# A change to a kernel

A Trainium2 kernel in Tile. Each change is traced through the code before it is run; then its result is given, and at the end why.

## The inputs

From the reference program:

~~~python
D_MODEL = 1024
BATCH = 1
SEQ = 1024
DEPTH = 2
N_MIXERS = 2
CONV_WIDTH = 31
HGRN_HEADS = 8
HGRN_DK = D_MODEL // HGRN_HEADS
HGRN_DV = D_MODEL // HGRN_HEADS
FORGET_DIM = HGRN_HEADS * HGRN_DK
CHUNK = 64
D_FF = 4 * D_MODEL
N_CONV_LAYERS = (DEPTH + 1) // 2
N_HGRN_LAYERS = DEPTH // 2
EPS = 1e-6
kernel_name = "hybrid_conformer_hgrn2_adaln_encoder"
_drawn_inputs = setup_inputs
def setup_inputs(seed: int = 0) -> dict:
    key = jax.random.key(seed)
    ks = jax.random.split(key, 20)
    f32 = jnp.float32
    D = D_MODEL
    def nrm(k, shape, scale):
        return jax.random.normal(k, shape, f32) * scale
    return {
        "x": nrm(ks[0], (BATCH, SEQ, D), 1.0),
        "c": nrm(ks[1], (BATCH, D), 1.0),
        "norm1_g": 1.0 + nrm(ks[2], (DEPTH, D), 0.05),
        "norm2_g": 1.0 + nrm(ks[3], (DEPTH, D), 0.05),
        "ada_w": nrm(ks[4], (DEPTH, D, 6 * D), 0.5 * D ** -0.5),
        "ada_b": nrm(ks[5], (DEPTH, 6 * D), 0.01),
        "mlp_w1": nrm(ks[6], (DEPTH, D, D_FF), D ** -0.5),
        "mlp_w2": nrm(ks[7], (DEPTH, D_FF, D), D_FF ** -0.5),
        "conv_w_in": nrm(ks[8], (N_CONV_LAYERS, D, 2 * D), D ** -0.5),
        "conv_dw_w": nrm(ks[9], (N_CONV_LAYERS, CONV_WIDTH, D), CONV_WIDTH ** -0.5),
        "conv_dw_b": nrm(ks[10], (N_CONV_LAYERS, D), 0.01),
        "conv_ln_g": 1.0 + nrm(ks[11], (N_CONV_LAYERS, D), 0.05),
        "conv_ln_b": nrm(ks[12], (N_CONV_LAYERS, D), 0.01),
        "conv_w_out": nrm(ks[13], (N_CONV_LAYERS, D, D), D ** -0.5),
        "hgrn_w_in": nrm(ks[14], (N_HGRN_LAYERS, D, 5 * D), D ** -0.5),
        "hgrn_lb_logits": nrm(ks[15], (DEPTH, FORGET_DIM), 0.5),
        "hgrn_gn_g": 1.0 + nrm(ks[16], (N_HGRN_LAYERS, D), 0.05),
        "hgrn_w_out": nrm(ks[17], (N_HGRN_LAYERS, D, D), D ** -0.5),
        "final_g": 1.0 + nrm(ks[18], (D,), 0.05),
    }
def setup_inputs(seed=0):
    import zlib
    import numpy as np
    out = dict(_drawn_inputs(seed))
    spreads = {}
    factors = {'norm1_g': 3.638,
     'conv_dw_b': 8.0,
     'conv_ln_g': 4.896,
     'conv_ln_b': 8.0,
     'hgrn_lb_logits': 6.935,
     'hgrn_gn_g': 6.413}
    for name, (base, spread) in spreads.items():
        noise = np.random.default_rng([zlib.crc32(name.encode()), seed]).standard_normal(out[name].shape)
        drawn = base * np.exp(spread * noise) if base else spread * noise
        out[name] = __import__('jax').numpy.asarray(drawn.astype(out[name].dtype))
    for name, factor in factors.items():
        out[name] = (out[name] * factor).astype(out[name].dtype)
    return out
~~~

## The kernel

This version passes the check below. Parts that the changes do not touch are left out, as marked.

~~~python
import itertools
import concourse.bass as bass
import numpy as np
from concourse import mybir
F32 = mybir.dt.float32
F32R = mybir.dt.float32r
U8 = mybir.dt.uint8
I32 = mybir.dt.int32
AF = mybir.ActivationFunctionType
ALU = mybir.AluOpType
P = 128
D = 1024
T = 1024
NB = D // P
H = 512
# ... lines 16 to 22 left out
LEVELS = [1, 2, 4, 8, 16, 32, 64]
GATES = [[], [0], [], [1], [], [2], [], [3], [4, 5, 6, 7]]
QUOTA = [5] + [17] * 7 + [5, 10, 10, 10, 10, 10, 13]
NORM = 3
VSPLIT = 72
AT = [(1, 0, 8), (2, 0, 5), (2, 0, 6)]
DN = 202
DV = 172
NWIN = 3
G = 256
NG = D // G
PASS = [range(0, 5), range(5, 8)]
KEPT = [3, 4]
# ... lines 36 to 49 stand in the diff
SN = [(2, 1), (2, 2), (2, 4)]
SQ = [(1, 1), (1, 2), (1, 4)]
KEEP = 3
QT = 256
AW = 8
PW = [("co", 3), ("co", 4)]
_VECS = [("c", 8), ("norm1_g", 16), ("norm2_g", 16), ("conv_dw_b", 8), ("conv_ln_g", 8), ("conv_ln_b", 8),
         ("hgrn_lb_logits", 16), ("hgrn_gn_g", 8), ("final_g", 8)]
VOFF = {}
_o = 0
# ... lines 60 to 63 left out
class K:
    def __init__(self, tc, ins, out):
        self.tc, self.nc, self.ins, self.out = tc, tc.nc, ins, out
        self.uid = self.ndg = 0
        self.pin = self.pins = False
        self.turn = {"acc": 0, "aux": 0}
        self.pq = self.kept = None
    def nm(self, s):
        self.uid += 1
        return f"{s}_{self.uid}"
    def t512(self, s="t"):
        return self.tp.tile([P, H], F32, tag="t", name=self.nm(s))
    def bank(self, tag):
        self.turn[tag] = (self.turn[tag] + 1) % 4
        pool = self.pq if self.pq is not None and self.turn[tag] == 3 else self.pp
        return pool.tile([P, H], F32, tag=tag, name=self.nm(tag))
    def acc(self):
        return self.bank("acc")
    def aux(self):
        return self.bank("aux")
    def plan(self):
# ... lines 85 to 89 left out
        def out(key, w):
            for b in range(NB):
                L.append(((key, b), [col(w, b)], "std" if b >= NB - KEEP else "spill"))
            for b in range(NB - KEEP - 1, -1, -1):
                L.append(((key, b, "again"), [], "again"))
        w_in = w_in.rearrange("(k p) (h n) -> p k h n", p=P, h=2)
        for ps in range(len(PASS)):
            for g in range(NG):
                for k in range(0, NB, 2):
                    L.append((("ci", ps, g, k // 2), [w_in[:, k + i, :, g * G:(g + 1) * G] for i in range(2)], "whole"))
        out("co", i["conv_w_out"][0])
        for l in range(2):
            if l == 1:
                hw = i["hgrn_w_in"][0]
                for h in range(NH + 1):
                    for part in (1, 2, 0):
                        if h < NH:
                            L.append((("hi", h, part), [col(hw, part * NB + h)], "std"))
                    for k in range(2 if h < NH and h % 2 == 0 else 0):
                        c = 3 * D + h * P
                        L.append((("hv", h, k), [rows(hw[k * H:(k + 1) * H, c:c + 2 * P])], "std"))
                    for g in GATES[h]:
                        L.append((("hi", g, 4), [col(hw, 4 * NB + g)], "std"))
                out("ho", i["hgrn_w_out"][0])
            w1 = i["mlp_w1"][l]
            for p in range(NPAIR):
                c = slice(2 * p * P, (2 * p + 2) * P)
                L.append((("w1", l, p), [rows(w1[k * KH * P:(k + 1) * KH * P, c]) for k in range(2)], "pair"))
        self.wlist = L
        self.windex = {e[0]: j for j, e in enumerate(L)}
        self.extra = {("co", b): ("sp", "a") for b in (3, 4)}
        self.wnext = self.fnext = 0
        self.raws = {}
        self.wready = {}
        self.wdram = {}
    def raw(self):
        return self.wp.tile([P, 1024], F32, tag="raw", name=self.nm("raw"), bufs=4)
    def fetch(self, upto):
        while self.fnext <= min(upto, len(self.wlist) - 1):
            key, aps, kind = self.wlist[self.fnext]
            self.raws[key] = []
            if kind == "whole":
                raw = self.raw()
                for i, ap in enumerate(aps):
                    self.nc.sync.dma_start(out=raw[:, self.hs(i)].rearrange("p (h n) -> p h n", h=2), in_=ap)
                self.raws[key].append(raw)
                self.fnext += 1
                continue
            for ap in aps:
                raw = self.raw()
                self.nc.sync.dma_start(out=raw.rearrange("p (k n) -> p k n", n=ap.shape[-1]), in_=ap)
                self.raws[key].append(raw)
            self.fnext += 1
    def prep(self, upto):
# ... lines 144 to 149 stand in the diff
                                "pair": self.prep_pair}[kind](key, aps, raws, kind)
            self.wnext += 1
    def wtiles(self, key):
        pool, tag = self.extra.get(key, ("wp", "w"))
        bufs = {} if key in self.extra else {"bufs": 6}
        return [getattr(self, pool).tile([P, 1024], F32R, tag=tag, name=self.nm(t), **bufs) for t in ("wh", "wl")]
    def prep_std(self, key, aps, raws, kind):
        nc = self.nc
        raw = raws[0]
        n = aps[0].shape[-1]
        wh, wl = self.wtiles(key)
        nc.scalar.copy(out=wh, in_=raw)
        eng = nc.gpsimd if key in PW else nc.vector
        eng.tensor_tensor(out=wl, in0=raw, in1=wh.bitcast(F32), op=ALU.subtract)
        if kind == "whole":
            return wh, wl
        if kind == "spill":
            self.wdram[key] = [self.dp.tile([P, 1024], F32, tag=t, name=t) for t in (self.nm("wd"), self.nm("wd"))]
            for d, w in zip(self.wdram[key], (wh, wl)):
                nc.sync.dma_start(out=d, in_=w.bitcast(F32))
        return [(wh[:, k * n:(k + 1) * n], wl[:, k * n:(k + 1) * n]) for k in range(1024 // n)]
    def prep_again(self, key, aps, raws, kind):
        w = self.wtiles(key)
# ... lines 173 to 204 stand in the diff
        return self.wready[key]
    def mm3(self, ps, w, cols, acts, among=None):
        n = len(acts)
        for k in range(n):
            hi, lo = acts[k][:, 0], acts[k][:, 1]
            wh, wl = (t[:, cols] for t in w[k])
            if among and k in among:
                among[k]()
            m = self.nc.tensor.matmul(ps, wh, hi, start=(k == 0), stop=False)
            if among and k in among:
                self.tc.keep_in_program_order(m)
            self.nc.tensor.matmul(ps, wh, lo, start=False, stop=False)
            self.nc.tensor.matmul(ps, wl, hi, start=False, stop=(k == n - 1))
    def mm3_paced(self, ps, w, acts, swap=False):
        n = len(acts)
        for k in range(n):
            hi, lo = acts[k] if swap else (acts[k][:, 0], acts[k][:, 1])
            wh, wl = w[k]
            for i, (a, b) in enumerate(((wh, hi), (wh, lo), (wl, hi))):
                m = self.nc.tensor.matmul(ps, a, b, start=(k == 0 and i == 0), stop=(k == n - 1 and i == 2))
                if self.pin or self.pins and k + i == 0:
                    self.tc.keep_in_program_order(m)
                    self.pin = False
                yield
    def split(self, dst, src, eng=None):
        self.nc.scalar.copy(out=dst[:, 0], in_=src)
        return (eng or self.nc.vector).tensor_tensor(out=dst[:, 1], in0=src, in1=dst[:, 0].bitcast(F32),
                                                     op=ALU.subtract)
    def setup(self):
# ... lines 234 to 247 left out
        self.AB = cp.tile([P, 2, 2, NB], F32, name="AB")
        self.cond = cp.tile([P, NB], F32, name="cond")
# ... lines 250 to 252 left out
    def V(self, name, layer=0):
        o = VOFF[name] + layer * NB
        return self.vec[:, o:o + NB]
    def setup_late(self):
        nc, sp = self.nc, self.sp
# ... lines 258 to 262 left out
        raw = None
        for i in range(n + 2):
            if i % 4 == 0:
                raw = self.raw()
                w = min(4, n + 2 - i) * G
                nc.sync.dma_start(out=raw[:, 0:w], in_=self.ins["dft"][:, i * G:i * G + w])
            src = raw[:, i % 4 * G:i % 4 * G + (G if i < n else DV)]
            hi, lo = (self.F[i][:, e].rearrange("p c f -> p (c f)") if i < n else self.Gm[:, e, i - n] for e in range(2))
            nc.scalar.copy(out=hi, in_=src)
            nc.vector.tensor_tensor(out=lo, in0=src, in1=hi.bitcast(F32), op=ALU.subtract)
        self.W = sp.tile([P, 2, D], F32, name="W")
# ... lines 274 to 281 left out
    def load_masks(self):
        nc = self.nc
        self.masks = self.sp.tile([P, len(LEVELS), P], U8, name="masks", bufs=1)
        st = self.raw()[:, 0:len(LEVELS) * P]
        nc.sync.dma_start(out=st, in_=self.ins["masks"])
        nc.scalar.copy(out=self.masks.rearrange("p l t -> p (l t)"), in_=st)
    def lower_bounds(self):
# ... lines 289 to 293 left out
        nc.vector.tensor_tensor(out=w[:, 0], in0=l0, in1=w[:, 2], op=ALU.subtract)
        nc.vector.tensor_tensor(out=w[:, 1], in0=l1, in1=w[:, 2], op=ALU.subtract)
        nc.scalar.activation(out=e, in_=e, func=AF.Exp)
        nc.vector.tensor_tensor(out=w[:, 2], in0=w[:, 0], in1=w[:, 1], op=ALU.add)
        nc.vector.reciprocal(out=w[:, 2], in_=w[:, 2])
        nc.vector.tensor_tensor(out=w[:, 0], in0=w[:, 0], in1=w[:, 2], op=ALU.mult)
        nc.vector.tensor_tensor(out=w[:, 1], in0=w[:, 1], in1=w[:, 2], op=ALU.mult)
        nc.vector.tensor_tensor(out=w[:, 1], in0=w[:, 0], in1=w[:, 1], op=ALU.add)
        nc.vector.tensor_tensor(out=w[:, 3], in0=w[:, 1], in1=w[:, 0], op=ALU.subtract)
        nc.vector.tensor_scalar(out=w[:, 4], in0=w[:, 3], scalar1=-1.0, scalar2=1.0, op0=ALU.mult, op1=ALU.add)
        self.lb, self.lbc = w[:, 3], w[:, 4]
    def ada_tile(self, bufs):
        if bufs == "raw":
            return self.raw()
        if bufs:
            return self.sp.tile([P, D], F32, tag="aw", name=self.nm("aw"), bufs=bufs)
        return self.hp.tile([P, D], F32, tag="h", name=self.nm("aw"))
    def cond_rows(self, bufs):
        nc = self.nc
        out = self.sp.tile([P, D], F32, tag="cond", name=self.nm("cond"), bufs=1) if bufs else self.ada_tile(bufs)
        if self.kept is not None:
            nc.sync.dma_start(out=out, in_=self.kept.broadcast_to([P, D]))
            return out
        self.kept = self.dp.tile([1, D], F32, name="kept")
        for s in range(2):
            c, v = (self.t512(t)[0:1] for t in ("c", "silu"))
            nc.sync.dma_start(out=c, in_=self.ins["c"][:, self.hs(s)])
            nc.scalar.activation(out=v, in_=c, func=AF.Sigmoid)
            nc.vector.tensor_tensor(out=v, in0=c, in1=v, op=ALU.mult)
            ps = self.acc()
            nc.tensor.matmul(ps, self.ones_m[0:1], v, start=True, stop=True)
# ... lines 325 to 336 stand in the diff
                                                   accum_out=m)
                if layer == 0 and part == 1:
                    self.tc.keep_in_program_order(i)
            else:
                nc.gpsimd.tensor_tensor(out=raw, in0=raw, in1=cond, op=ALU.mult)
                if late:
                    yield
                i = nc.scalar.activation(out=raw, in_=raw, func=AF.Copy, accum_out=m)
                if late:
                    self.tc.keep_in_program_order(i)
            if eng == "vector" or layer == part // 2 == 0:
                self.ada_done(layer, part, m, b, 1)
            elif b == NB - 1:
                self.ada_done(layer, part, self.mod[:, layer, part], 0, NB, nc.gpsimd)
            if not late:
                yield
    def ada_pe(self, layer, part):
        nc = self.nc
        ps = [self.acc() for _ in range(2)]
        for k in range(NB):
            raw = self.ada_tile(0)
            nc.sync.dma_start(out=raw, in_=self.ins["ada_w"][k * P:(k + 1) * P, :])
            for j in range(2):
                m = nc.tensor.matmul(ps[j][0:1], self.cond[:, k:k + 1], raw[:, self.hs(j)],
                                     start=(k == 0), stop=(k == NB - 1))
                self.tc.keep_in_program_order(m)
        rows = []
        for j in range(2):
            row = self.t512("row")[0:1]
            nc.scalar.copy(out=row, in_=ps[j][0:1])
# ... lines 367 to 371 left out
    def ada_done(self, layer, part, src, b, n, eng=None):
# ... lines 373 to 375 left out
        eng = eng or nc.vector
        eng.tensor_tensor(out=m, in0=src, in1=self.adab[:, o:o + n], op=ALU.add)
        if part in (1, 4):
# ... lines 379 to 385 left out
    def adas(self, items, bufs):
        cond = self.cond_rows(bufs)
        for layer, part in items:
# ... lines 389 to 397 left out
        for _ in range(3):
# ... lines 399 to 401 left out
    def newton(self, ps, n=4):
# ... lines 403 to 407 left out
    def spread(self, r, bank=None, pin=False):
# ... lines 409 to 419 left out
    def token_sums(self, ps, sq, pin=False):
# ... lines 421 to 425 left out
    def sumsq(self, srcs, npool=0, late=False):
# ... lines 427 to 429 left out
        for i in sorted(range(len(srcs)), key=lambda i: (i % n, i)):
# ... lines 431 to 435 left out
            eng, acc = (nc.vector, a) if i < n else (nc.gpsimd, pa)
# ... lines 437 to 445 left out
    def hs(self, s):
        return s if isinstance(s, slice) else slice(s * H, (s + 1) * H)
    def stages(self, srcs, npool=0, ps=None, bank=None, pool=None):
        st = {}
        acc = None
        n = srcs[0].shape[-1]
        for i, x in enumerate(srcs):
# ... lines 453 to 455 left out
            if i:
                eng = self.nc.gpsimd if i < npool else self.nc.vector
# ... lines 458 to 460 left out
        def sums():
# ... lines 462 to 466 left out
    def norm_among(self, layer, s, B, at):
        sums, spread, st = self.stages(self.xs(s)[::-1] if s else self.xs(s))
# ... lines 469 to 479 left out
    def mod_split(self, layer, n, b, t):
# ... lines 481 to 483 left out
        i = self.nc.vector.scalar_tensor_tensor(out=h[:, 1], in0=t, scalar=shift, in1=h[:, 0].bitcast(F32),
                                                op0=ALU.add, op1=ALU.subtract)
        return h, i
    def norm_mod(self, layer, n, s, r):
        ts, res = [], []
        for b in range(NB + 2):
            if b < NB:
                t, i = self.mod_scale(layer, n, s, b, r)
                ts.append(t)
                if b:
                    self.tc.keep_in_program_order(i)
            if b >= 2:
                h, i = self.mod_split(layer, n, b - 2, ts[b - 2])
                self.tc.keep_in_program_order(i)
                res.append(h)
        return res
    def pieces(self, pool, tag, bufs):
        t = [pool.tile([P, 2, H], F32, tag=tag, name=self.nm("ts"), bufs=bufs) for _ in range(KH // 2)]
        return [t[k // 2][:, k % 2] for k in range(KH)]
    def two(self):
        return self.sp.tile([P, 2, H], F32, tag="c", name=self.nm("c"), bufs=CB)
    def mlp_norm(self, layer, s, r, B):
        nc, sp = self.nc, self.sp
        pin = self.tc.keep_in_program_order
        shift = self.mod[:, layer, 3]
        sh1, sh2 = ([shift[:, j * KH + k:j * KH + k + 1] for k in range(KH)] for j in range(2))
        def scale(j, dst):
            for k in range(KH):
                b = j * KH + k
                i = nc.vector.scalar_tensor_tensor(out=dst[k], in0=self.x[b][:, self.hs(s)],
                                                   scalar=self.AB[:, layer, 1, b:b + 1], in1=r,
                                                   op0=ALU.mult, op1=ALU.mult)
# ... lines 516 to 563 stand in the diff
            if s:
                self.tc.keep_in_program_order(i)
    def start(self):
        nc = self.nc
        cond = self.cond_rows(AW)
        for s in range(2):
            self.load_x(s)
        scale = self.ada(0, 1, cond, lambda: self.ada_tile(AW), "vector")
        ps = self.aux()
        for s in range(2):
            sums, _, _ = self.stages(self.xs(s), ps=ps[:, 4 * s:], pool=self.sp)
            sums()
        r = self.newton(ps, 8)
        rs = [self.spread(r[:, 4 * s:4 * s + 4], pin=True) for s in range(2)]
        for _ in scale:
            pass
        self.ada_pe(0, 0)
        h = [[self.hp.tile([P, 2, H], F32R, tag="h", name=self.nm("h")) for _ in range(NB)] for _ in range(2)]
        def scale(b, s, c):
            t = self.t512("h")[:, c]
            nc.vector.scalar_tensor_tensor(out=t, in0=self.x[b][:, self.hs(s)][:, c], scalar=self.AB[:, 0, 0, b:b + 1],
                                           in1=rs[s][:, c], op0=ALU.mult, op1=ALU.mult)
            return b, s, c, t
        def split(b, s, c, t):
            bias = self.gcol(0, 0, b)
            hi, lo = (h[s][b][:, e, c] for e in range(2))
            nc.scalar.activation(out=hi, in_=t, func=AF.Identity, bias=bias)
            nc.vector.scalar_tensor_tensor(out=lo, in0=t, scalar=bias, in1=hi.bitcast(F32),
                                           op0=ALU.add, op1=ALU.subtract)
        first = (PASS[0].stop - 4) * P
        self.prep(0)
        parts = [(b, s, c) for b in range(NB) for s, c in ((0, slice(0, H)), (1, slice(0, first)))]
# ... lines 596 to 609 left out
    def conv_in(self, ps, g, h, U):
        nc = self.nc
        banks = {t: self.acc() if i < 3 else self.mbank() for i, t in enumerate(PASS[ps])}
        for kp in range(NB // 2):
            wh, wl = self.weights(("ci", ps, g, kp))
            for k in range(2 * kp, 2 * kp + 2):
                a, b = (w[:, self.hs(k % 2)] for w in (wh, wl))
                for t, bank in banks.items():
                    c = slice(t % 4 * P, (t % 4 + 1) * P)
                    hi, lo = (h[t // 4][k][:, e, c] for e in range(2))
# ... lines 620 to 624 left out
        for t, bank in banks.items():
# ... lines 626 to 638 left out
    def forward(self, s, g, U):
        nc = self.nc
        Y = []
        for j in range(NWIN):
            ps = self.aux()
            ts = [(i, 4 * s + t) for i, (w, t) in enumerate(SHIFTS) if w == j and 0 <= 4 * s + t < NB]
            for c in range(2):
                out = ps[:, c * G:(c + 1) * G]
                for n, (i, t) in enumerate(ts):
                    fh, fl = (self.F[i][:, e, c] for e in range(2))
                    hi, lo = (U[g, t][:, e] for e in range(2))
# ... lines 650 to 663 left out
    def backward(self, s, g, Y, ys, sums):
# ... lines 665 to 673 left out
        for b in range(G // P):
            y = self.yp.tile([P, H], F32, tag="y", name=self.nm("y"))
            n = g * G // P + b
            bias = self.V("conv_dw_b")[:, n:n + 1]
            nc.scalar.activation(out=y, in_=banks[b], func=AF.Identity, bias=bias)
            if n == 1:
                sums.append(self.qp.tile([P, H], F32, tag="sq", name=self.nm("ysum")))
# ... lines 681 to 683 left out
    def conv_norm(self, ys, sums, s, z):
# ... lines 685 to 689 left out
        nc.scalar.copy(out=m, in_=mu)
        a = [None, None]
        for b in sorted(range(NB), key=lambda b: (b % len(CPOOL), b in CPOOL)):
            y = ys[b]
            pool = b in CPOOL
            eng = nc.gpsimd if pool else nc.vector
# ... lines 696 to 705 left out
        ps = self.mbank()
# ... lines 707 to 709 left out
        yield
        ts = []
        pin = self.tc.keep_in_program_order if s else lambda i: None
        def scale(b):
            i = nc.vector.scalar_tensor_tensor(out=ys[b], in0=ys[b], scalar=self.V("conv_ln_g")[:, b:b + 1], in1=r,
                                               op0=ALU.mult, op1=ALU.mult)
            if b:
                pin(i)
            t = self.t512("sg")
            nc.scalar.activation(out=t, in_=ys[b], func=AF.Sigmoid, bias=self.V("conv_ln_b")[:, b:b + 1])
            ts.append(t)
        def swish(b):
            pin(nc.vector.scalar_tensor_tensor(out=ts[b], in0=ys[b], scalar=self.V("conv_ln_b")[:, b:b + 1], in1=ts[b],
                                               op0=ALU.add, op1=ALU.mult))
        def split(b):
            z.append(self.hp.tile([P, 2, H], F32R, tag="h", name=self.nm("z")))
            i = self.split(z[b], ts[b], nc.gpsimd if b % 2 else None)
            if not b % 2:
                pin(i)
        for b in range(NB + 2):
            for n, f in enumerate((scale, swish, split)):
                if 0 <= b - n < NB:
                    f(b - n)
            yield
    def conv_layer(self, h):
        nc, tc = self.nc, self.tc
        z = [[], []]
        with tc.tile_pool(name="y", bufs=2 * NB) as self.yp:
            Y, S, U = [[], []], [[], []], {}
            norm = iter(())
            with tc.tile_pool(name="conv", bufs=1) as self.sp:
# ... lines 741 to 754 stand in the diff
                        go()
                        if prev:
                            F = self.forward(*prev, U)
                        go()
                        go()
                        if prev:
                            self.backward(*prev, F, Y[prev[0]], S[prev[0]])
                            if prev == (0, NG - 1):
                                norm = self.conv_norm(Y[0], S[0], 0, z[0])
                        go()
                        prev = (ps, g)
                F = self.forward(*prev, U)
                self.x = [self.xp.tile([P, T], F32, tag="x", name=self.nm("x")) for _ in range(NB)]
                for s in range(2):
                    self.load_x(s)
                for _ in norm:
                    pass
                self.backward(*prev, F, Y[1], S[1])
            with tc.tile_pool(name="convout", bufs=6) as self.sp:
                norm = self.conv_norm(Y[1], S[1], 1, z[1])
                with tc.high_priority():
                    for _ in range(6):
                        next(norm)
                def step():
                    for _ in range(2):
                        with tc.high_priority():
                            next(norm, None)
# ... lines 782 to 788 stand in the diff
            b = NB - 1 - n if s else n
            w = self.weights((key, b, "again") if s and n >= KEEP else (key, b), 0 if s and n < KEEP else 3)
            ps = self.acc()
            self.mm3(ps, w, slice(0, P), z[s], among.get((n,)))
            self.residual(ps, layer, 2, b, s)
            step()
    def hidden(self, layer, B, step=lambda: None, among={}):
        nc = self.nc
        A = {i: [self.dp.tile([P, T], F32, tag=t, name=t) for t in (self.nm("hid") for _ in range(NT))]
             for i in ORDER2}
        st = {}
        def evict(ps):
            e = self.t512("e")
            nc.scalar.copy(out=e, in_=ps)
            return e
        def put(ps, e, c):
            nc.vector.tensor_tensor(out=c, in0=ps, in1=e, op=ALU.add)
            nc.vector.scalar_tensor_tensor(out=c, in0=c, scalar=0.0, in1=c, op0=ALU.max, op1=ALU.mult)
            return c
        def store(p, i, c):
            nc.sync.dma_start(out=A[i][p // 2][:, self.hs(p % 2)], in_=c)
        def sub(a, b, out=None):
# ... lines 811 to 864 stand in the diff
        return A
    def output(self, layer, A, mid, step=lambda n: None):
        nc = self.nc
        w2 = self.ins["mlp_w2"][layer].rearrange("(t e k p) n -> t k p e n", p=P, k=2, e=2)
        seq = [(i, t) for i in ORDER2 for t in range(NT)]
        last = layer == 1
        NL = len(seq) - (NT if last else 0)
        R, R1 = {}, {}
        raws, sums, ops = {}, {}, {}
        a3 = lambda x: x.rearrange("p (e n) -> p e n", e=2)
        def wload(t, o, k, dst, pin=True):
            i = nc.sync.dma_start(out=a3(dst), in_=w2[t, k][:, :, o * H:(o + 1) * H])
            if pin:
                self.tc.keep_in_program_order(i)
            return dst
        def hold():
            return self.hp.tile([P, T], F32, tag="h", name=self.nm("hold"))
        def aload(i, t, early):
            a = self.raw() if early else self.two().rearrange("p e n -> p (e n)")
            nc.sync.dma_start(out=a, in_=A[i][t])
            return a
        def load(i, t, early=False):
            if i == 1:
                R1[t] = wload(t, 0, 0, hold(), t >= READY)
            elif i == 5:
                R[t] = wload(t, 1, 0, hold())
            raw = {5: (1, 1), 3: (0, 1), 7: (1, 0), 2: (0, 1), 4: (1, 1)}.get(i)
            raws[i, t] = aload(i, t, early), raw and wload(t, *raw, self.raw())
        def add(i, t):
            act, raw = raws.pop((i, t))
            out, a, b, op = {1: (R1.get(t), None, None, None), 5: (R.get(t), R.get(t), raw, ALU.add),
                             6: (R.get(t), R.get(t), R1.get(t), ALU.subtract),
                             3: (R.get(t), raw, R.get(t), ALU.subtract),
                             7: (R1.get(t), R1.get(t), raw, ALU.subtract)}.get(i, (raw, None, None, None))
            if op is not None:
                nc.gpsimd.tensor_tensor(out=out, in0=a, in1=b, op=op)
            sums[i, t] = act, out
        def split2(src, pl, tag, bufs):
            hi, lo = (pl.tile([P, T], F32R, tag=tag, name=self.nm("o"), **bufs) for _ in range(2))
# ... lines 904 to 906 left out
        def split(i, t):
            act, w = sums.pop((i, t))
            ops[i, t] = split2(w, self.wp, "w", {"bufs": 6}), split2(act, self.sp, "hx", {"bufs": 12})
        def products(ps, w, act, k, first, stop, n=H):
            (wh, wl), (hi, lo) = w, act
            for j in range(4):
                c = slice(k * H + j * P, k * H + (j + 1) * P)
                m = nc.tensor.matmul(ps[j], wh[:, c], hi, start=first, stop=False, skip_group_check=True)
                if self.pin:
                    self.tc.keep_in_program_order(m)
                    self.pin = False
                nc.tensor.matmul(ps[j], wh[:, c], lo, start=False, stop=False, skip_group_check=True)
                nc.tensor.matmul(ps[j], wl[:, c], hi, start=False, stop=stop, skip_group_check=True)
# ... lines 920 to 960 left out
        i, W, fs = 4, {}, []
        for q in range(2):
            cols = slice(H + q * QT, H + (q + 1) * QT)
            ps = [(self.aux if q else self.acc)()[:, 0:QT] for _ in range(4)]
            for t in range(NT):
# ... lines 966 to 973 left out
                a = self.sp.tile([P, 2, 2, QT], F32R, tag="hx", name=self.nm("o"), bufs=12)
                src = a3(act)[:, :, q * QT:(q + 1) * QT]
# ... lines 976 to 981 left out
    def hgrn_in(self, hd, h, out, among={}):
        nc = self.nc
        sp = self.sp
# ... lines 985 to 995 left out
        F = [sp.tile([P, T], F32, tag="e4", name=self.nm("F"), bufs=3) for _ in range(2)]
        KK = [sp.tile([P, T], F32, tag="k4", name=self.nm("K"), bufs=5) for _ in range(2)]
# ... lines 998 to 1045 left out
    def scan(self, hd, e):
        nc, sp = self.nc, self.sp
        F, KK, QQ, q, ks, V = (e[n] for n in ("F", "KK", "QQ", "q", "ks", "V"))
        V = V[hd % 2]
# ... lines 1050 to 1058 left out
        A, B = KK
        dec = [(F[0], 0), (F[1], 0)]
        for li, c in enumerate(LEVELS):
# ... lines 1062 to 1089 left out
            A = N
# ... lines 1091 to 1106 left out
            else:
                src = lambda j: self.view(dec[0][0], dec[0][1] + j, [[2 * nb, 2], [2, nb]])
# ... lines 1109 to 1216 left out
        for i, _ in enumerate(scan):
# ... lines 1218 to 1220 left out
    def hgrn_layer(self, h):
# ... lines 1222 to 1225 left out
        gen = self.adas([(1, 2), (1, 4), (1, 3), (1, 5)], "raw")
        V, vals = {}, iter(())
        for hd in range(NH + 1):
            e = {}
            if hd < NH:
                self.M.append(self.xp.tile([P, T], F32, tag="x", name=self.nm("m")))
# ... lines 1232 to 1268 left out
    def finish(self, s, r=None, npool=NB):
        nc = self.nc
        if r is None:
            sums, spread, st = self.stages(self.xs(s))
# ... lines 1273 to 1293 left out
                tc.tile_pool(name="hp", bufs=2 * NB) as self.hp, tc.tile_pool(name="wp", bufs=3) as self.wp, \
# ... lines 1295 to 1312 left out
    def rest(self, z):
        tc, nc = self.tc, self.nc
        B = {}
        with tc.tile_pool(name="mlp0", bufs=1) as self.sp:
            self.lower_bounds()
            gen = self.adas([(0, 5)], "raw")
            self.out_proj("co", z, 0, 1, among=self.norm_among(0, 0, B, OA))
            A = self.hidden(0, B, lambda: next(gen, None), self.norm_among(0, 1, B, OB))
            gen = self.adas([(1, 1), (1, 0)], "raw")
# ... lines 1322 to 1335 left out
    def part2(self, h2):
# ... lines 1337 to 1347 left out
        B = {}
        with tc.tile_pool(name="mlp1", bufs=1) as self.sp:
            self.out_proj("ho", z, 1, 0)
            self.out_proj("ho", z, 1, 1, among=self.norm_among(1, 0, B, OA))
            A = self.hidden(1, B, among=self.norm_among(1, 1, B, OB))
# ... lines 1353 to 1368 left out
    on = f <= DN // 2
    def dft(n, ok, scale=1.0):
# ... lines 1371 to 1386 left out
def kernel(**inputs):
# ... lines 1388 to 1392 left out
    aps = {n: nc.dram_tensor(f"in_{n}", a.shape, mybir.dt.from_np(a.dtype), kind="ExternalInput").ap()
# ... lines 1394 to 1399 left out
~~~

## The check

Each version is built for the chip and then run in the instruction-level simulator with its race detector on. The run must end, and the outputs must be finite and agree with the reference within bounds. A version can fail by a data race, a semaphore race, a deadlock, NaN or inf, wrong values, a read of memory that it has not written, or a refusal by the build. The simulator fills memory that was never written with NaN and refuses most reads of bytes that still belong to an earlier tile. Tile gives a tile its slot at its first write; tiles of one tag take their slots in the order in which the code first writes them, while other ready work may be reordered; a deadlock over slots is found when the kernel is built.

## Change 1, to the kernel above

~~~diff
--- before.py
+++ after.py
@@ -36,14 +36,15 @@
 SHIFTS = [(j, t) for j in range(NWIN) for t in range(-1, 5)
           if any(0 <= P * t + p - DV * j + PAD < DV + KW - 1 for p in range(P))]
 CPOOL = (5, 6, 7)
-OA = [(0, 4), (1, 2), (1, 3)]
-OB = [(0, 1, 3), (1, 1, 2), (1, 1, 3)]
+OA = [(0, 4), (2, 0), (2, 1)]
+OB = [(0, 1, 3), (1, 2, 0), (1, 2, 1)]
 NPAIR = FF // P // 2
 KH = NB // 2
 ORDER = [1, 2, 5, 6, 3, 7, 4]
 CB = 3
 READY = 4
 EARLY = 2
+EORDER = [5, 3, 6, 7, 4]
 ORDER2 = [1, 5, 6, 3, 7, 2, 4]
 NT = NPAIR // 2
 OUTS = {1: [(0, 1)], 5: [(1, 0)], 6: [(0, 0)], 3: [(0, 0)], 7: [(1, 0), (1, 1)], 2: [(0, 1)], 4: [(1, 1)]}
@@ -144,6 +145,9 @@
         while self.wnext <= min(upto, len(self.wlist) - 1):
             self.fetch(self.wnext)
             key, aps, kind = self.wlist[self.wnext]
+            if kind == "pair" and key[2] == 0:
+                self.prep_early(key[1])
+                continue
             raws = self.raws.pop(key)
             self.wready[key] = {"std": self.prep_std, "spill": self.prep_std, "again": self.prep_again,
                                 "whole": self.prep_std,
@@ -173,32 +177,49 @@
         for t, d in zip(w, self.wdram[key[:2]]):
             self.nc.sync.dma_start(out=t.bitcast(F32), in_=d)
         return [tuple(t[:, k * P:(k + 1) * P] for t in w) for k in range(NB)]
-    def prep_pair(self, key, aps, raws, kind):
+    def pair(self, raws):
         nc = self.nc
         r1, r2 = (r.rearrange("p (k n) -> p k n", n=2 * P) for r in raws)
         a11, a21, a12, a22 = (r[:, :, j * P:(j + 1) * P] for r in (r1, r2) for j in range(2))
         s1 = self.t512("s1").rearrange("p (k n) -> p k n", n=P)
         ops = {}
-        def split(i, a):
+        src = {1: a11, 2: a12, 5: s1, 6: a11, 3: a12, 7: a21, 4: a22}
+        sums = [(s1, a21, a22, ALU.add), (a21, a11, a21, ALU.subtract), (a11, s1, a11, ALU.subtract),
+                (a12, a12, a11, ALU.subtract)]
+        need = {1: 0, 2: 0, 5: 2, 6: 3}
+        def run(i):
+            while 4 - len(sums) < need.get(i, 4):
+                out, a, b, op = sums.pop(0)
+                nc.gpsimd.tensor_tensor(out=out, in0=a, in1=b, op=op)
             w = self.wp.tile([P, 2, KH * P], F32R, tag="w", name=self.nm("wp"), bufs=6)
             hi, lo = (w[:, j].rearrange("p (k n) -> p k n", n=P) for j in range(2))
-            nc.scalar.copy(out=hi, in_=a)
-            nc.vector.tensor_tensor(out=lo, in0=a, in1=hi.bitcast(F32), op=ALU.subtract)
+            nc.scalar.copy(out=hi, in_=src[i])
+            nc.vector.tensor_tensor(out=lo, in0=src[i], in1=hi.bitcast(F32), op=ALU.subtract)
             ops[i] = w
-        def add(out, a, b, op=ALU.subtract):
-            nc.gpsimd.tensor_tensor(out=out, in0=a, in1=b, op=op)
-        split(1, a11)
-        split(2, a12)
-        add(s1, a21, a22, ALU.add)
-        add(a21, a11, a21)
-        split(5, s1)
-        add(a11, s1, a11)
-        split(6, a11)
-        add(a12, a12, a11)
-        split(3, a12)
-        split(7, a21)
-        split(4, a22)
+        return ops, run
+    def prep_pair(self, key, aps, raws, kind):
+        ops, run = self.pair(raws)
+        for i in ORDER:
+            run(i)
         return ops
+    def prep_early(self, layer):
+        self.fetch(self.wnext + EARLY - 1)
+        pairs = []
+        for p in range(EARLY):
+            key = ("w1", layer, p)
+            pairs.append(self.pair(self.raws.pop(key)))
+            self.wready[key] = pairs[p][0]
+        self.wnext += EARLY
+        self.early = [(p, i) for p in range(EARLY) for i in ORDER[:2]] + [(p, i) for i in EORDER for p in range(EARLY)]
+        self.pairs = pairs
+        self.prep_next(2 * EARLY)
+    def prep_next(self, n=1):
+        for _ in range(n):
+            if self.early:
+                p, i = self.early.pop(0)
+                self.pairs[p][1](i)
+                if i == EORDER[-1]:
+                    self.pairs[p] = None
     def weights(self, key, ahead=2):
         if ahead:
             self.prep(self.windex[key] + ahead)
@@ -325,12 +346,21 @@
             nc.scalar.copy(out=out[:, self.hs(s)], in_=ps)
         nc.sync.dma_start(out=self.kept, in_=out[0:1])
         return out
-    def ada(self, layer, part, cond, tile, eng="vector", late=False):
-        nc = self.nc
-        for b in range(NB):
+    def ada(self, layer, part, cond, tile, eng="vector", late=False, ahead=0):
+        nc = self.nc
+        def load(b):
             raw = tile()
             o = (layer * 6 + part) * NB + b
             nc.sync.dma_start(out=raw, in_=self.ins["ada_t"][o * P:(o + 1) * P, :])
+            return raw
+        raws = []
+        for b in range(NB):
+            if ahead and b == 0:
+                raws.append(load(0))
+                yield
+            if b + ahead < NB:
+                raws.append(load(b + ahead))
+            raw = raws.pop(0)
             m = self.mod[:, layer, part, b:b + 1]
             if eng == "vector":
                 i = nc.vector.scalar_tensor_tensor(out=raw, in0=raw, scalar=1.0, in1=cond, op0=ALU.mult, op1=ALU.mult,
@@ -516,48 +546,67 @@
                 if b:
                     pin(i)
             return dst
-        def split(src, shifts, pool, tag, bufs=None):
+        def split(src, shifts):
             res = []
-            more = {"bufs": bufs} if bufs else {}
             for k in range(KH):
-                h = pool.tile([P, 2, H], F32R, tag=tag, name=self.nm("h"), **more)
-                hi = h[:, 0].bitcast(F32)
-                if shifts is None:
-                    nc.scalar.copy(out=h[:, 0], in_=src[k])
-                    i = nc.vector.tensor_tensor(out=h[:, 1], in0=src[k], in1=hi, op=ALU.subtract)
-                else:
-                    nc.scalar.activation(out=h[:, 0], in_=src[k], func=AF.Identity, bias=shifts[k])
-                    i = nc.vector.scalar_tensor_tensor(out=h[:, 1], in0=src[k], scalar=shifts[k], in1=hi,
-                                                       op0=ALU.add, op1=ALU.subtract)
-                pin(i)
+                h = self.hp.tile([P, 2, H], F32R, tag="h", name=self.nm("h"))
+                nc.scalar.activation(out=h[:, 0], in_=src[k], func=AF.Identity, bias=shifts[k])
+                pin(nc.vector.scalar_tensor_tensor(out=h[:, 1], in0=src[k], scalar=shifts[k],
+                                                   in1=h[:, 0].bitcast(F32), op0=ALU.add, op1=ALU.subtract))
                 res.append(h)
             return res
         if s == 0:
             t21 = [t[:, j] for t in (self.two() for _ in range(KH // 2)) for j in range(2)]
             self.t11 = scale(0, self.pieces(sp, "hx", 12))
-            B[1] = split(self.t11, sh1, self.hp, "h")
+            B[1] = split(self.t11, sh1)
             self.t21 = scale(1, t21)
-            B[2] = split(self.t21, sh2, self.hp, "h")
+            B[2] = split(self.t21, sh2)
             return
         d = self.rp.tile([P, KH], F32, tag="dsh", name=self.nm("dsh"), bufs=1)
         nc.vector.tensor_tensor(out=d, in0=shift[:, KH:], in1=shift[:, 0:KH], op=ALU.subtract)
         t11, t21 = self.t11, self.t21
-        def sub(out, a, b, eng=nc.vector):
+        t12, t22 = (self.pieces(sp, "hx", 12) for _ in range(2))
+        def scale1(dst, j):
+            def f(k):
+                b = j * KH + k
+                pin(nc.vector.scalar_tensor_tensor(out=dst[k], in0=self.x[b][:, self.hs(s)],
+                                                   scalar=self.AB[:, layer, 1, b:b + 1], in1=r,
+                                                   op0=ALU.mult, op1=ALU.mult))
+            return f
+        def sub(out, a, b):
+            return lambda k: pin(nc.vector.tensor_tensor(out=out[k], in0=a[k], in1=b[k], op=ALU.subtract))
+        dsh = [d[:, k:k + 1] for k in range(KH)]
+        todo = [(5, (scale1(t12, 0), sub(t11, t12, t11)), t11, None, "h"),
+                (3, (scale1(t22, 1),), t22, sh2, "hx"),
+                (6, (sub(t11, t22, t11),), t11, sh2, "h"),
+                (7, (sub(t12, t22, t12),), t12, dsh, "hx"),
+                (4, (sub(t21, t21, t11),), t21, None, "hx")]
+        late = []
+        def low():
+            src, h, sh = late.pop(0)
+            hi = h[:, 0].bitcast(F32)
+            if sh is None:
+                pin(nc.vector.tensor_tensor(out=h[:, 1], in0=src, in1=hi, op=ALU.subtract))
+            else:
+                pin(nc.vector.scalar_tensor_tensor(out=h[:, 1], in0=src, scalar=sh, in1=hi,
+                                                   op0=ALU.add, op1=ALU.subtract))
+        for i, make, src, sh, tag in todo:
+            B[i] = []
             for k in range(KH):
-                i = eng.tensor_tensor(out=out[k], in0=a[k], in1=b[k], op=ALU.subtract)
-                if eng is nc.vector:
-                    pin(i)
-        t12 = scale(0, self.pieces(sp, "hx", 12))
-        sub(t11, t12, t11)
-        B[5] = split(t11, None, self.hp, "h")
-        t22 = scale(1, self.pieces(sp, "hx", 12))
-        sub(t11, t22, t11)
-        B[6] = split(t11, sh2, self.hp, "h")
-        sub(t12, t22, t12, nc.gpsimd)
-        B[3] = split(t22, sh2, sp, "hx", 12)
-        sub(t21, t21, t11, nc.gpsimd)
-        B[7] = split(t12, [d[:, k:k + 1] for k in range(KH)], sp, "hx", 12)
-        B[4] = split(t21, None, sp, "hx", 12)
+                for f in make:
+                    f(k)
+                pool, bufs = (self.hp, {}) if tag == "h" else (sp, {"bufs": 12})
+                h = pool.tile([P, 2, H], F32R, tag=tag, name=self.nm("h"), **bufs)
+                if sh is None:
+                    nc.scalar.copy(out=h[:, 0], in_=src[k])
+                else:
+                    nc.scalar.activation(out=h[:, 0], in_=src[k], func=AF.Identity, bias=sh[k])
+                B[i].append(h)
+                late.append((src[k], h, sh and sh[k]))
+                if len(late) > (1 if i == 5 else 2):
+                    low()
+        while late:
+            low()
     def load_x(self, s):
         for b in range(NB):
             i = self.nc.sync.dma_start(out=self.x[b][:, self.hs(s)], in_=self.ins["x"][b * P:(b + 1) * P, self.hs(s)])
@@ -741,14 +790,14 @@
                 self.setup_late()
                 cond = self.sp.tile([P, D], F32, name="condc")
                 nc.sync.dma_start(out=cond, in_=self.kept.broadcast_to([P, D]))
-                gen = itertools.chain(*(self.ada(0, part, cond, self.raw, "vector") for part in (2, 4, 3)))
+                gen = itertools.chain(*(self.ada(0, part, cond, self.raw, "vector", ahead=1) for part in (2, 4, 3)))
                 prev = None
                 for ps in range(2):
                     for g in range(NG):
                         ci = self.conv_in(ps, g, h, U)
                         def go():
                             next(ci)
-                            for _ in range(1 if ps or g else 0):
+                            for _ in range((0, 2, 2, 2, 1, 0, 0, 0)[ps * NG + g]):
                                 next(gen, None)
                             for _ in range(ps):
                                 next(norm, None)
@@ -782,7 +831,8 @@
                 self.out_proj("co", z, 0, 0, step=step)
                 for _ in norm:
                     pass
-        assert next(gen, None) is None
+        for _ in gen:
+            raise AssertionError
         return z
     def out_proj(self, key, z, layer, s, step=lambda: None, among={}):
         for n in range(NB):
@@ -811,54 +861,77 @@
             out = self.qp.tile([P, H], F32, tag="sq", name=self.nm("t")) if out is None else out
             nc.gpsimd.tensor_tensor(out=out, in0=a, in1=b, op=ALU.subtract)
             return out
-        def product(p, i):
-            W = self.weights(("w1", layer, p), 1 if p < NPAIR - 1 else 0)
-            d = st.setdefault(p, {})
+        def begin(p, i):
+            d = st.setdefault(p, {"done": set()})
+            if p < EARLY:
+                self.prep_next()
+                if (p, i) == (1, EORDER[3]):
+                    self.fetch(self.windex["w1", layer, EARLY])
+                ahead = (p, i) == (0, EORDER[4])
+                d["w", i] = self.weights(("w1", layer, p), EARLY if ahead else 0)[i]
+            else:
+                d["w", i] = self.weights(("w1", layer, p), 1 if p < NPAIR - 1 else 0)[i]
             if i in (1, 5):
                 d["bank", i] = self.acc()
             elif i in (2, 4):
                 d["bank", i] = self.aux()
+        def products(p, i, k):
+            d = st[p]
             ps = d["bank", {6: 1, 7: 1, 3: 5}.get(i, i)]
-            f = among.get((p, i), {})
-            for k in range(KH):
-                wh, wl = (W[i][:, j, k * P:(k + 1) * P] for j in range(2))
+            wh, wl = (d["w", i][:, j, k * P:(k + 1) * P] for j in range(2))
+            hi, lo = B[i][k][:, 0], B[i][k][:, 1]
+            f = among.get((p, i), {}).get(k)
+            if f:
+                f()
                 hi, lo = B[i][k][:, 0], B[i][k][:, 1]
-                if k in f:
-                    f[k]()
-                m = nc.tensor.matmul(ps, wh, hi, start=(k == 0 and i not in (3, 6, 7)), stop=False,
-                                     skip_group_check=True)
-                if k in f:
-                    self.tc.keep_in_program_order(m)
-                nc.tensor.matmul(ps, wh, lo, start=False, stop=False, skip_group_check=True)
-                nc.tensor.matmul(ps, wl, hi, start=False, stop=(k == KH - 1), skip_group_check=True)
+            m = nc.tensor.matmul(ps, wh, hi, start=(k == 0 and i not in (3, 6, 7)), stop=False,
+                                 skip_group_check=True)
+            if f:
+                self.tc.keep_in_program_order(m)
+            nc.tensor.matmul(ps, wh, lo, start=False, stop=False, skip_group_check=True)
+            nc.tensor.matmul(ps, wl, hi, start=False, stop=(k == KH - 1), skip_group_check=True)
+        def end(p, i):
+            d = st[p]
+            done = d["done"]
+            done.add(i)
             if i in (1, 5, 6, 7):
-                d["e", i] = evict(ps)
+                d["e", i] = evict(d["bank", {6: 1, 7: 1}.get(i, i)])
             if i == 2:
                 d["c"] = self.two()
-                d["b12"] = put(ps, d["e", 1], d["c"][:, 0])
-            elif i == 3:
-                d["b11"] = put(ps, d["e", 6], d["c"][:, 1])
+                d["b12"] = put(d["bank", 2], d["e", 1], d["c"][:, 0])
+            elif i in (3, 6) and {3, 6} <= done:
+                d["b11"] = put(d["bank", 5], d["e", 6], d["c"][:, 1])
                 store(p, 1, d["b11"])
                 d["t1"] = sub(d["b12"], d["b11"])
                 store(p, 5, d["t1"])
             elif i == 7:
                 d["c"] = self.two()
-                d["b21"] = put(ps, d["e", 5], d["c"][:, 0])
+                d["b21"] = put(d["bank", 1], d["e", 5], d["c"][:, 0])
                 store(p, 2, d["b21"])
             elif i == 4:
-                b22 = put(ps, d["e", 7], d["c"][:, 1])
+                b22 = put(d["bank", 4], d["e", 7], d["c"][:, 1])
                 store(p, 3, b22)
                 t2 = sub(b22, d["t1"])
                 store(p, 6, t2)
                 store(p, 4, sub(d["b21"], t2))
                 store(p, 7, sub(b22, d["b12"], d["b12"]))
                 step()
+        def product(p, i):
+            begin(p, i)
+            for k in range(KH):
+                products(p, i, k)
+            end(p, i)
         for p in range(EARLY):
             for i in ORDER[:2]:
                 product(p, i)
-        for i in ORDER[2:]:
+        for i in EORDER:
             for p in range(EARLY):
-                product(p, i)
+                begin(p, i)
+            for k in range(KH):
+                for p in range(EARLY):
+                    products(p, i, k)
+            for p in range(EARLY):
+                end(p, i)
         for p in range(EARLY, NPAIR):
             for i in ORDER:
                 product(p, i)
~~~

### Trace

Step 1, the hunks in order.
- OA, OB: the stages of `norm_among` move to other products. EORDER is new: 5, 3, 6, 7, 4.
- `prep`: an entry of kind "pair" with `key[2] == 0` goes to `prep_early`.
- `pair`/`prep_pair`/`prep_early`/`prep_next`: the seven splits of a pair (tag "w", 6 slots) become callable one at a time. Raws stay in tag "raw" (4 slots), `s1` in tag "t".
- `ada`: optional load one trip ahead (tag "raw").
- `mlp_norm`: s=1 is reordered to 5, 3, 6, 7, 4 with low parts delayed (tags "hx" 12 slots, "h").
- `conv_layer`: `ahead=1` and a table of `gen` steps; the exhaustion check is rewritten.
- `hidden`: `begin`/`products`/`end`, with the two early pairs interleaved per k.

Step 2, `ada`. Does the generator finish? With `ahead=1` each part yields once at b=0 and then 8 times, so 9, and three parts give 27. Four `go()` calls per group times (0+2+2+2+1) give 28 calls of `next`. The 28th exhausts it, so `for _ in gen: raise` stays silent. Each trip pops the raw loaded one trip before; at b=7 no load happens and the last raw is popped. Two raws are live at most, out of 4.

Step 3, `mlp_norm`, s=1, slots of "hx". t11 takes 2 tiles, t12 2, t22 2, B[3] 4: ten. B[7] k=0,1 make twelve. k=2 needs t22's first tile, last read by `sub(t12, t22, t12)` at k=1 and by low parts already popped. k=3 needs t22's second, read by the sub of k=3, written just before. B[4] k=0 uses t12's first tile, whose lows of k=0,1 are out, since `late` holds at most two. k=1 uses t11's first tile after subs k=0,1; k=2 uses t12's second, whose k=3 low is popped at the end of B[4] k=1; k=3 uses t11's second. No shortage. In-place values: t11 becomes T12-T11 for 5, then T22-T12+T11 for 6; lows of 5 must read before 6 overwrites. When 6 starts, two lows are left and both belong to 3, so 5's are all written. t12 becomes T22-T12, t21 is reduced by t11: the same values as the removed code.

Step 4, `hidden`, the arithmetic. Product 5 opens bank 5 and e5 is evicted before 3 adds to that bank. 6 adds to bank 1 and e6 is evicted. Then `{3, 6} <= done` fires `put(d["bank", 5], d["e", 6], ...)`, M5+M3+M1+M6, as before. In ORDER (6 before 3) it fires at 3. 7 adds to bank 1, e7 is evicted, and b21 takes bank 1 plus e5. Does `end` find its banks? `{6: 1, 7: 1}.get(5, 5)` is 5, and 1 is itself. `B[5]` is filled in the last among stage at (1,2,1), ahead of EORDER's first product. The sums agree.

Step 5, `pair`. `need` for 5 is 2 sums: s1, then a21 = a11-a21. For 3, `need.get(3, 4)` runs all four: a11 = s1-a11 and a12 = a12-a11. a11 is read by split 1 earlier, s1 by split 5. Split 6 then reads a11 and split 7 reads a21. The contents match.

Step 6, tag "w" in the early phase, if nothing comes between. `prep_next(2 * EARLY)` takes four slots: (0,1), (0,2), (1,1), (1,2). `begin(0,1)` preps (0,5), `begin(0,2)` preps (1,5): six. `begin(1,1)` preps (0,3), reusing (0,1)'s slot, whose products are written. The pattern holds to (1,4), prepped at `begin(1,6)`. Then pair 2 is fetched at (1,7) and prepped at (0,4). That plan presumes that pair 2 was not prepped earlier. Is it so?

Step 7, who calls `prep` ahead of `hidden`. `out_proj` calls `self.weights((key, b, "again") if s and n >= KEEP else (key, b), 0 if s and n < KEEP else 3)`. The list for "co" ends with again entries for b = 4, 3, 2, 1, 0, followed for l=0 directly by w1 pairs 0, 1, 2. For s=1:
- n=5, b=2: index+3 is pair 0. `prep_early(0)` fetches pairs 0 and 1 (four raws, all 4 slots), sets `wnext` to pair 2 and splits four w tiles.
- n=6, b=1: index+3 is pair 1, already below `wnext`.
- n=7, b=0: index+3 is pair 2. `while self.wnext <= min(upto, ...)` holds, `key[2]` is 2, so `prep_pair` is traced in full.
So seven w tiles and two raws of pair 2 are written in code before `begin(0,1)` writes (0,5)'s w tile.

Step 8, does that order matter? Tiles of one tag are first written in code order. In "w" the order becomes (0,1), (0,2), (1,1), (1,2), pair 2's seven, then (0,5). Pair 2's first raw needs a "raw" slot; all four belong to pairs 0 and 1, whose raws are still read by the deferred splits: r1 holds a12 until (p,3), r2 holds a22 until (p,4). Those splits write w tiles that must come after pair 2's w tiles. Pair 2's w tiles need pair 2's raws. That is a cycle. Independently, even with raws free, pair 2 would need seven w slots of six, none released before `for p in range(EARLY, NPAIR)`, while (0,5) waits behind them. In the old code all of pairs 0 and 1 preceded pair 2 in the tag, and their raws were free by then.

Step 9, can reordering escape? The scheduler may hoist other ready work, but not the order of first writes within "w", and the raw release depends on all accessors. Neither branch opens. "ho" meets the same at layer 1.

Step 10, weighing. Arithmetic, banks, hx slots and the ada steps come out sound. The lookahead of 3 at the last "again" block of `out_proj` places pair 2 in front of the deferred splits, and the slot cycle does not depend on timing. The build's scheduling should run out of ready instructions there, before any value is computed. The forecast is a deadlock found at build.

Verdict before the run: it deadlocks (chance of passing: 5 in 100).

### Result

The version deadlocked.

~~~text
DeadlockException: Deadlock detected!
Tile raw_615_3610 (needed by I-3611, InstDMACopy from kernel.py::141) is waiting for a slot of tag 'raw' of pool 'wp' (bufs=4); all of that tag's slots are held by raw_603_3536, raw_604_3538, raw_605_3540, raw_606_3542.
Tile cond_1152_6613 (needed by I-6614, InstDMACopy from kernel.py::336) is waiting for a slot of tag 'cond' of pool 'mlp0' (bufs=1); all of that tag's slots are held by cond_753_4130.
If the tiles on a line above must be live at the same time, raise bufs= for their tag or give some of them another tag.
  line 1469, in kernel: with _tile.TileContext(nc, schedule_with_timeline_sim=True) as tc:
~~~

## Trying a fix

Step 8 found this fault. raw_603, raw_604, raw_605 and raw_606 are the raws of pairs 0 and 1; raw_615 is pair 2's, fetched at n=7. The cond line is downstream. The lookahead must stop at pair 1; `out_proj` is the one place, for both "co" and "ho".

~~~diff
--- before.py
+++ after.py
@@ -838,5 +838,6 @@
         for n in range(NB):
             b = NB - 1 - n if s else n
-            w = self.weights((key, b, "again") if s and n >= KEEP else (key, b), 0 if s and n < KEEP else 3)
+            ahead = min(3, NB - n + EARLY - 1) if s else 3
+            w = self.weights((key, b, "again") if s and n >= KEEP else (key, b), 0 if s and n < KEEP else ahead)
             ps = self.acc()
             self.mm3(ps, w, slice(0, P), z[s], among.get((n,)))
~~~

At s=1 the lookahead is 3 up to n=6 and 2 at n=7, so it ends at pair 1. The ten deferred splits are then written by `begin(1,6)`, before pair 2's raws at (1,7) and its w tiles at (0,4). No tile is added. What remains is a second fault hidden behind this one: `s1` and the evicted tiles share tag "t", whose count is left out, and the moved norm stages take banks. Chance of passing: 84 in 100.

The patched version passed the check.

The pass bears out that the cycle needed the lookahead into pair 2 at n=7, with the deferred splits kept as they are; the patched version was not run on a chip. The patch cures the fault for the check, adds no dependency and keeps the change: its own plan loads pair 2 at (1,7). "The one place" is too strong: a guard in `prep` before its fetch would also do. "3 up to n=6" is false for n=0 to 2, where it is 0. The tag "t" and bank worry rested on left-out lines.

## Why change 1 failed

The rule that decides the case is the builder's stated one: tiles of one tag are first written in code order, whatever else is reordered. Before the change `prep_pair` wrote all splits of pairs 0 and 1 before pair 2's tiles, so the lookahead of 3 was harmless. The change left ten splits pending in `self.early` and kept that lookahead.

On a chip. The build stops while the instructions are being ordered, so no program exists and nothing reaches a chip.

The trace in hindsight. Steps 7 and 8 decided it: the lookahead at n=7 reaches pair 2 while ten early splits are pending.

Step 8 is false in "r1 holds a12 until (p,3)". `for r in (r1, r2) for j in range(2)` gives r1 a11 and a21, so its last split is (p,7); a12 is in r2. The cycle stands.

Step 4's "last among stage at (1,2,1)" rests partly on the left-out lines of `norm_among`. Step 8's second obstacle, seven "w" tiles for six slots, has no run of its own; the shorter lookahead removes it too. The `ada`, "hx" and product steps are not tested by the build failure; the patched version keeps that code and passed.

To carry over. When a change defers part of a prefetched item's work, follow every caller of the prefetch, with its lookahead, and check that none traces the next item's tiles of the same tags ahead of the deferred ones where those tiles need slots that only the deferred work releases.
